# A change to a kernel

A Trainium2 kernel in raw Bass. Each change is traced through the code before it is run; then its result is given, and at the end why.

## The inputs

From the reference program:

~~~python
D_MODEL = 1024
BATCH = 1
SEQ = 512
DEPTH = 2
DEC_BATCH = 1
DEC_SEQ = 64
PAST_LEN = 128
CHUNK = 64
N_A = DEPTH // 2
N_B = DEPTH - N_A
RET_HEADS = 4
RET_DK = D_MODEL // RET_HEADS
RET_DV = 2 * RET_DK
RET_V = RET_HEADS * RET_DV
FOX_HEADS = 16
FOX_DH = D_MODEL // FOX_HEADS
FOX_W = FOX_HEADS * FOX_DH
D_FF = 2816
Q_BLOCK = 128
ROPE_BASE = 10000.0
EPS = 1e-6
kernel_name = "yoco_retention_fox_macaron_stream"
_drawn_inputs = setup_inputs
def setup_inputs(seed: int = 0) -> dict:
    key = jax.random.key(seed)
    ks = jax.random.split(key, 24)
    nrm = lambda k, shape, scale: jax.random.normal(k, shape, jnp.float32) * scale
    gain = lambda k, shape: 1.0 + 0.05 * jax.random.normal(k, shape, jnp.float32)
    return {
        'x_prompt': nrm(ks[0], (BATCH, SEQ, D_MODEL), 1.0),
        'x_sample': nrm(ks[1], (DEC_BATCH, DEC_SEQ, D_MODEL), 1.0),
        'state_ret': nrm(ks[2], (N_A, DEC_BATCH, RET_HEADS, RET_DK, RET_DV), 0.1),
        'cache_k': nrm(ks[3], (DEC_BATCH, PAST_LEN, FOX_HEADS, FOX_DH), 1.0),
        'cache_v': nrm(ks[4], (DEC_BATCH, PAST_LEN, FOX_HEADS, FOX_DH), 1.0),
        'cache_logf': jax.nn.log_sigmoid(3.0 + nrm(ks[5], (DEC_BATCH, PAST_LEN, FOX_HEADS), 1.0)),
        'ffn1_g': gain(ks[6], (DEPTH, D_MODEL)),
        'ffn1_w_in': nrm(ks[7], (DEPTH, D_MODEL, 2 * D_FF), D_MODEL ** -0.5),
        'ffn1_w_out': nrm(ks[8], (DEPTH, D_FF, D_MODEL), D_FF ** -0.5),
        'mix_g': gain(ks[9], (DEPTH, D_MODEL)),
        'ffn2_g': gain(ks[10], (DEPTH, D_MODEL)),
        'ffn2_w_in': nrm(ks[11], (DEPTH, D_MODEL, 2 * D_FF), D_MODEL ** -0.5),
        'ffn2_w_out': nrm(ks[12], (DEPTH, D_FF, D_MODEL), D_FF ** -0.5),
        'ret_w_in': nrm(ks[13], (N_A, D_MODEL, 2 * D_MODEL + 2 * RET_V), D_MODEL ** -0.5),
        'ret_gn_g': gain(ks[14], (N_A, RET_V)),
        'ret_w_out': nrm(ks[15], (N_A, RET_V, D_MODEL), RET_V ** -0.5),
        'kv_g': gain(ks[16], (D_MODEL,)),
        'fox_w_kvf': nrm(ks[17], (D_MODEL, 2 * FOX_W + FOX_HEADS), D_MODEL ** -0.5),
        'fox_b_f': jnp.linspace(1.0, 5.0, FOX_HEADS, dtype=jnp.float32) + nrm(ks[18], (FOX_HEADS,), 0.1),
        'fox_w_q': nrm(ks[19], (N_B, D_MODEL, FOX_W), D_MODEL ** -0.5),
        'fox_w_out': nrm(ks[20], (N_B, FOX_W, D_MODEL), FOX_W ** -0.5),
        'final_g': gain(ks[21], (D_MODEL,)),
    }
def setup_inputs(seed=0):
    import zlib
    import numpy as np
    out = dict(_drawn_inputs(seed))
    spreads = {}
    factors = {'state_ret': 6.378, 'cache_logf': 4.347}
    for name, (base, spread) in spreads.items():
        noise = np.random.default_rng([zlib.crc32(name.encode()), seed]).standard_normal(out[name].shape)
        drawn = base * np.exp(spread * noise) if base else spread * noise
        out[name] = __import__('jax').numpy.asarray(drawn.astype(out[name].dtype))
    for name, factor in factors.items():
        out[name] = (out[name] * factor).astype(out[name].dtype)
    return out
~~~

## The kernel

This version passes the check below. Parts that the changes do not touch are left out, as marked.

~~~python
from contextlib import ExitStack
import numpy as np
import concourse.bass as bass
from concourse import mybir
F32 = mybir.dt.float32
F32R = mybir.dt.float32r
BF16 = mybir.dt.bfloat16
I32 = mybir.dt.int32
ALU = mybir.AluOpType
ACT = mybir.ActivationFunctionType
AX_X = mybir.AxisListType.X
P = 128
D = 1024
KD = D // P
TP, TS = 512, 64
T = TP + TS
TA = T // 2
# ... lines 18 to 21 left out
FF_PARTS = [(0, 8), (8, 8), (16, 6)]
LAST = len(FF_PARTS) - 1
HEADS = 4
# ... lines 25 to 29 left out
RAW, SPLIT = 4, 2
DEEP = 4
SPREAD_AT = 6
SQUARES_AT = 4
TAIL_STEPS = 13
FFNS = ("ffn1_0", "ffn2_0", "ffn1_1", "ffn2_1")
QUADS = KD // 2
G11, S2, S1, S3, G12, S4, U22 = range(7)
ENTRY = [4, 5, 6, 0, 1, 2, 3]
# ... lines 39 to 45 stand in the diff
SOFF = [0, 128, 384, 768]
S_TILES = ((3, 1, 2, 0), (1, 3, 2, 0))
MAX_ORDER = ((1, 1), (0, 3), (0, 1), (0, 2), (0, 0), (1, 3), (1, 2), (1, 0))
S_SCORED = ({3: 2, 2: 5, 0: 5, 1: 3}, {1: 1, 3: 4, 2: 6, 0: 6})
S_PLACE = ({3: (2, 0), 2: (3, 0), 0: (3, 384), 1: (6, 0)}, {3: (4, 0), 2: (5, 0), 0: (5, 384), 1: (7, 0)})
# ... lines 51 to 55 left out
PT_PLACE = (((2, 0), (3, 0), (6, 0)), ((4, 0), (5, 0), (6, 256)))
# ... lines 57 to 59 left out
S_BANK_RET = [5, 7, 4, 6, 5]
# ... lines 61 to 64 left out
GN_STEPS = 2 * TT + 3 + 3 * 3
# ... lines 66 to 100 left out
def encoder(nc, A, O):
    sections, group0 = [], {}
    def ffn_sections(name):
        for part, (j0, n) in enumerate(FF_PARTS):
# ... lines 105 to 113 left out
    first, units_of, blocks, following, at = {}, {}, {}, {}, 0
    for n, (name, units, kt) in enumerate(sections):
        assert units % 4 == 0
        first[name], units_of[name], blocks[name] = at, units, kt
        then = sections[n + 1] if n + 1 < len(sections) else None
# ... lines 119 to 134 left out
    RET = first["ret"]
    RET_P = [RET, RET + 12, RET + 32, RET + 52]
    RET_O = [RET + 24, RET + 44, RET + 64, RET + 72]
# ... lines 138 to 149 left out
    with ExitStack() as ctx:
        def sem(name):
            return ctx.enter_context(nc.semaphore(name))
        base = nc.sbuf_base + (-nc.sbuf_base) % 64
        place = {"fixed": base}
        def sb(region, name, shape, dt=F32):
            size = int(np.prod(shape[1:])) * mybir.dt.size(dt)
            off = place[region]
            place[region] = off + size + (-size) % 32
            assert place[region] <= nc.sbuf_usable_end, (name, place[region])
            return nc.alloc_sbuf_tensor_at(name, list(shape), dt, offset=off)
# ... lines 161 to 167 left out
        ws = sb("fixed", "ws", [P, 4, 4, P])
# ... lines 169 to 171 left out
        rstd = sb("fixed", "rstd", [P, T])
# ... lines 173 to 191 left out
        acth = sb("ffn", "acth", [P, KD, T], F32R)
        actl = sb("ffn", "actl", [P, KD, T], F32R)
        place["tail"] = place["ffn"]
        p1, u2, u5 = [sb("ffn", n, [P, TA]) for n in ("p1", "u2", "u5")]
        place["entry"] = place["ffn"]
        gate = sb("ffn", "gate", [P, 2, T])
        up = sb("ffn", "up", [P, 2, T])
        xf = sb("entry", "xf", [P, 2, 2, T])
        assert place["entry"] == place["ffn"]
        mix = sb("ffn", "mix", [P, 2, 3, TA])
        xmh = sb("ffn", "xmh", [P, QUADS, 3, TA], F32R)
        xml = sb("ffn", "xml", [P, QUADS, 3, TA], F32R)
# ... lines 204 to 233 left out
        kvt = sb("kv", "kvt", [P, 2, T])
        kvtok = sb("kv", "kvtok", [P, 2, TT, P])
# ... lines 236 to 271 left out
        ssx = sb("io", "ssx", [P, TT])
# ... lines 273 to 278 stand in the diff
        def pair_psum(bank):
            end = 512 * (bank + 1)
            return ps[:, :, :].rearrange("p b c -> p (b c)")[:, end - TA:end - TA + T]
        kT_dram = nc.dram_tensor("kT_scratch", (D, T), F32, kind="Internal").ap()
        cum_dram = nc.dram_tensor("cum_scratch", (FOX_HEADS, T + PAST), F32, kind="Internal").ap()
        raw_ready = [sem(f"raw_ready{i}") for i in range(RAW)]
        pair_in = [sem(f"pair_in{i}") for i in range(RAW)]
        sums_ready = sem("sums_ready")
        fhi_ready = sem("fhi_ready")
        factor_ready = sem("factor_ready")
        made = sem("made")
        p1_ready = sem("p1_ready")
        stepped = sem("stepped")
        prod_ready = sem("prod_ready")
# ... lines 293 to 298 left out
        unit_done = sem("unit_done")
        taken = sem("taken")
# ... lines 301 to 320 left out
        diag_ready = sem("diag_ready")
# ... lines 322 to 328 stand in the diff
        rope_mul = sem("rope_mul")
# ... lines 330 to 357 left out
        sn_stored = sem("sn_stored")
        kvt_done = sem("kvt_done")
        x_free = sem("x_free")
        kvtok_ready = sem("kvtok_ready")
        kT_stored = [sem(f"kT_stored{i}") for i in range(2)]
        kv_stored = [sem(f"kv_stored{i}") for i in range(2)]
# ... lines 364 to 395 left out
        yt_done = sem("yt_done")
        ytok_ready = sem("ytok_ready")
# ... lines 398 to 412 left out
        def quarter(g, row, col):
            return raw[:, (2 * g + row) % RAW, :, :].rearrange("p (q r) n -> p r q n", r=2)[:, col, :, :]
# ... lines 415 to 433 left out
        def apart(eng):
            eng.wait_ge(setup, 1)
        @block.sync
        def _(sp):
# ... lines 438 to 444 stand in the diff
            def load_pair(g, row, src):
# ... lines 446 to 452 stand in the diff
            def tiles_of(w):
                return w.rearrange("(k p) (j n) -> j p k n", p=P, n=P)
            def ffn(w_in, w_out, name):
                w_in, w_out = tiles_of(w_in), tiles_of(w_out)
                for part, (j0, n) in enumerate(FF_PARTS):
                    g0, u1 = group0[name, part], first[f"{name}_out{part}"]
                    for i in range(n):
                        for row in range(2):
                            if g0 + i >= 2:
                                load_pair(g0 + i, row, w_in[j0 + i + KF * row])
                    for j in range(KD):
                        load(u1 + j, j, w_out[j][:, j0:j0 + n, :], n)
# ... lines 465 to 487 left out
            def ret_in_loads(u0, hd):
                tiles = [c0 + w * hd + c for c0, w in ((0, 2), (KD, 2), (2 * KD, 4), (4 * KD, 4)) for c in range(w)]
# ... lines 490 to 505 left out
            sp.wait_ge(cum_ready, 1)
            sp.dma_start(cum_dram, cumf[:, :]).then_inc(cum_stored, 16)
            ffn(A["ffn1_w_in"][1], A["ffn1_w_out"][1], "ffn1_1")
            q_w = tiles_of(A["fox_w_q"][0])
            for u in range(4):
                load(first["q"] + u, u, q_w[u], KD)
            for n in range(2):
# ... lines 513 to 519 stand in the diff
            sample_values = O["v_sample"][0].rearrange("n (t e) d -> t n (e d)", e=2)
            sums = cum_dram.rearrange("(t e) n -> t e n", e=2)
            def keys(t):
                b, got = t % 2, keys_in[t % 2]
                sp.dma_start(kTp[:, b, :], new_keys[t]).then_inc(got, 16)
                for e in range(2):
                    sp.dma_start(bias[:, b, e, :], sums[t][e:e + 1, 0:TP].to_broadcast((P, TP))).then_inc(got, 16)
# ... lines 527 to 554 left out
            for n, t in enumerate(TAIL_ORDER):
                sp.wait_ge(*((y_dve, TAIL_DVE.index(t) + 1) if t in TAIL_DVE else (y_act, TAIL_ACT.index(t) + 1)))
                out = O["y_prompt"][0, P * t:P * t + P, :] if t < 4 else O["y_sample"][0]
                sp.dma_start(out, ytok[0:ROWS[t], t, :]).then_inc(y_stored, 16)
            sp.wait_ge(y_stored, 16 * TT)
        def split_hi(act, u, q, s, kt):
# ... lines 561 to 567 stand in the diff
        def split_lo(dve, u, q, s, kt):
            dve.wait_ge(hi_ready, u + 1)
            nc.vector.tensor_tensor(slot(wl, s, kt), raw[:, s, 0:kt, :], slot(wh, s, kt).bitcast(F32),
                                    ALU.subtract).then_inc(lo_ready, 1)
# ... lines 572 to 581 stand in the diff
            if i in SUMS:
                act.wait_ge(sums_ready, 4 * g + SUMS.index(i) + 1)
            else:
# ... lines 585 to 594 stand in the diff
                def split_at(a):
                    kt = following[name] if last and a >= 4 else blocks[name]
                    if kt is not None:
                        split(eng, u0 + 4 * i + a, u0 // 4 + i + a // 4, a % 4, kt)
# ... lines 599 to 607 stand in the diff
                            split_at(3)
                        if after_first is not None:
                            after_first()
                    take(i, s)
            four(0, start=True)
            if n4 > 2:
                with eng.Fori(1, n4 - 1) as i:
                    four(i)
            four(n4 - 1, last=True)
        @block.scalar
        def _(act):
            n_x = [0]
            def x_tile(j, gain):
                n_x[0] += 1
                nc.scalar.activation(xh[:, j, :], h[:, j, :], ACT.Copy, scale=gains[:, gain + j:gain + j + 1]) \
                    .then_inc(xhi_ready, 1)
            def fetch(n, q, ready, plain=True, rows=range(2)):
                index = x_index[n, q, plain]
                for r in rows:
# ... lines 627 to 630 left out
                    gain = (G_FFN1, G_FFN2)[n % 2] + KD * (n // 2)
# ... lines 632 to 641 left out
            def ffn(name, gain, entry=None, between=None):
                for part, (j0, n) in enumerate(FF_PARTS):
                    g0, u1 = group0[name, part], first[f"{name}_out{part}"]
                    def activated(i):
                        act.wait_ge(prod_ready, g0 + i + 1)
                        nc.scalar.copy(acth[:, i, :], up[:, (g0 + i) % 2, :]).then_inc(act_hi, 1)
# ... lines 648 to 654 stand in the diff
                        for a in more:
                            factor_hi(act, a, G11)
                            factor_hi(act, a, S2)
                        if i == 0 and part == 0 and between is not None:
                            between()
                        if i == 1 and part == 0 and entry is not None:
                            entry()
# ... lines 662 to 672 stand in the diff
                    activated(n - 1)
                    split_hi(act, u1 + 1, u1 // 4, 1, n)
                    def take_out(i, s):
                        if part == LAST and gain is not None:
                            act.wait_ge(taken, u1 + 4 * i + s + 1)
# ... lines 678 to 684 stand in the diff
                    .then_inc(ytok_ready, 1)
                nc.scalar.copy(ytok[0:TS, 4, P * j:P * j + P], ps[0:TS, 5 + 2 * (j % 2), 0:P]).then_inc(ytok_ready, 1)
            for g0, name in ((G_FFN1, "ffn1_g"), (G_MIX, "mix_g"), (G_FFN2, "ffn2_g"), (G_GN, "ret_gn_g")):
                act.dma_start(grow[g0:g0 + 16, :], A[name].rearrange("l (k p) -> (l k) p", p=P)) \
                    .then_inc(grow_in if g0 != G_FFN1 else grow0_in, 16)
# ... lines 690 to 735 left out
            def head(hd):
                def ahead(u):
# ... lines 738 to 788 left out
                for f in range(4):
# ... lines 790 to 792 left out
                    nc.scalar.copy((ogh if hd < HEADS - 1 else ogh2)[:, f, :], ogt[:, f, :]).then_inc(ogh_ready, 1)
            for hd in range(HEADS):
                head(hd)
            for n in range(KD):
                u = RET_O[HEADS - 1] + n
# ... lines 798 to 805 stand in the diff
                if n % 2:
                    x_hi(1, n // 2)
            act.wait_ge(sp_stored, 16 * HEADS)
            ffn("ffn2_0", G_KV)
            def take_kv(n0):
                def take(i, s):
                    n = n0 + 4 * i + s
                    if n == 3:
                        act.wait_ge(fwp_ready, 2)
                        nc.scalar.copy(fwh[:, :, :], fwp[:, :, :]).then_inc(fwh_ready, 1)
                    if n == KD:
                        act.wait_ge(gate_step, GATE_ABS)
                        nc.scalar.activation(le[:, :], la[:, :], ACT.Exp, scale=-1.0).then_inc(exp_ready, 1)
                    if n >= 2:
                        act.wait_ge(kv_stored[s % 2], 32 * (n // 2))
                    if KD + 2 <= n < KD + 2 + QUADS:
                        fetch(2, n - KD - 2, lambda j: None, plain=False)
                        x_hi(2, n - KD - 2, plain=False)
                    if n == 2 * KD - 2:
                        for q in range(QUADS):
                            fetch(2, q, lambda j: None)
                            act.wait_ge(*((x_free, 2 * q + 2) if q < QUADS - 1 else (unit_done, first["ffn1_1_out0"])))
                            x_hi(2, q, turned=False)
                    act.wait_ge(kvt_done, n + 1)
                    nc.scalar.copy(kvtok[:, s % 2, 0:4, :], ps[:, 4 + 2 * (s % 2), :]
                                   .rearrange("p (i d) -> p i d", i=4)).then_inc(kvtok_ready, 1)
# ... lines 832 to 838 stand in the diff
                act.wait_ge(f_stored, 32)
                act.wait_ge(cum_stored, 16)
            ffn("ffn1_1", G_MIX + KD, kv_out)
            def ahead(u):
# ... lines 843 to 862 left out
            def copy_third(t, e):
                bank, c0 = PT_PLACE[e][2]
# ... lines 865 to 896 left out
            def take_fox(i, s):
                n = 4 * i + s
                fetch(3, n // 2, lambda j: act.wait_ge(taken, first["fox_out"] + j + 1), rows=(n % 2,))
                if n % 2:
# ... lines 901 to 907 stand in the diff
            act.wait_ge(tail_step, TAIL_STEPS)
# ... lines 909 to 913 left out
        def _(dve):
            n_x, n_norm, n_newton = [0], [0], [0]
            def x_tile(j, gain):
                n_x[0] += 1
                dve.wait_ge(xhi_ready, n_x[0])
                nc.vector.scalar_tensor_tensor(xl[:, j, :], h[:, j, :], gains[:, gain + j:gain + j + 1],
                                               xh[:, j, :].bitcast(F32), ALU.mult, ALU.subtract).then_inc(x_ready, 1)
# ... lines 921 to 968 left out
            def take_rstd(bank=4):
                dve.wait_ge(spread, n_norm[0])
                nc.vector.tensor_copy(rstd[:, :], pair_psum(bank)).then_inc(rstd_ready, 1)
                dve.wait_ge(rstd_ready, n_norm[0])
# ... lines 973 to 978 stand in the diff
                                               ALU.mult, ALU.add).then_inc(taken, 1)
# ... lines 980 to 986 stand in the diff
                if j >= 2:
# ... lines 988 to 990 left out
            def ffn(name, gain, roots=None, scales=None, entry=None):
                for part, (j0, n) in enumerate(FF_PARTS):
# ... lines 993 to 999 stand in the diff
                        g, b = g0 + i, (g0 + i) % 2
                        dve.wait_ge(act_hi, g + 1)
                        nc.vector.tensor_tensor(actl[:, i, :], up[:, b, :], acth[:, i, :].bitcast(F32),
                                                ALU.subtract).then_inc(act_ready, 1)
                    for i in range(n):
                        g, b = g0 + i, (g0 + i) % 2
                        more = [g + 1] if i < n - 1 else []
                        norm = part == 0 and i == 0
# ... lines 1008 to 1014 stand in the diff
                        dve.wait_ge(p1_ready, g + 1)
                        if g:
                            dve.wait_ge(stepped, STEPS * g)
                        nc.vector.tensor_tensor(u2[:, :], bank(S2), p1[:, :], ALU.add).then_inc(stepped, 1)
# ... lines 1019 to 1032 left out
                        for a in more:
                            factor_lo(dve, a, S1)
                            factor_lo(dve, a, S3)
                        if i == 1 and part == 0 and entry is not None:
# ... lines 1037 to 1061 stand in the diff
                            factor_lo(dve, a, U22)
                    gated(n - 1)
                    activated(n - 1)
                    split_lo(dve, u1 + 1, None, 1, n)
                    def take_out(i, s):
# ... lines 1067 to 1074 stand in the diff
            def turned_odd(q):
                dve.wait_ge(xt_ready, 2 * q + 2)
# ... lines 1077 to 1079 left out
            x_mix(0, 0)
# ... lines 1081 to 1086 stand in the diff
            x_lo(0, 1)
            factor_lo(dve, 0, S3)
# ... lines 1089 to 1093 left out
            factor_lo(dve, 0, S4)
            factor_lo(dve, 0, U22)
# ... lines 1096 to 1101 stand in the diff
            nc.vector.tensor_copy(trib[:, :], const[:, C_TRI:C_TRI + P]).then_inc(masks_ready, 1)
            nc.vector.tensor_copy(trisb[:, :], const[:, C_TRIS:C_TRIS + TS]).then_inc(masks_ready, 1)
            def head(hd):
                u0 = RET_P[hd]
                def take_own(hd, u, s):
                    def scaled(out, factor):
# ... lines 1108 to 1202 left out
                g0, n = GN_STEPS * hd, 0
# ... lines 1204 to 1249 left out
            for n in range(KD):
                u = RET_O[HEADS - 1] + n
# ... lines 1252 to 1259 stand in the diff
                    x_lo(1, n // 2)
            ffn("ffn2_0", G_KV, lambda: token_rstd(7), lambda: take_rstd(6))
# ... lines 1262 to 1302 left out
            def take_kv(u0, n0):
                def take(i, s):
# ... lines 1305 to 1331 left out
                            x_lo(2, q, turned=False)
# ... lines 1333 to 1339 stand in the diff
                dve.wait_ge(f_stored, 32)
                dve.wait_ge(cum_stored, 16)
            ffn("ffn1_1", G_MIX + KD, entry=kv_out)
            def take_q(n, place):
                dve.wait_ge(unit_done, first["q"] + n + 1)
# ... lines 1345 to 1349 left out
            def max_heads(t):
                dve.wait_ge(keys_in[t % 2], 16 * KEY_LOADS * (t // 2 + 1))
                for e, i in MAX_ORDER:
                    dve.wait_ge(qk_done, 7 * t + S_SCORED[e][i])
                    bank, c0 = S_PLACE[e][i]
# ... lines 1355 to 1359 left out
            def normalise_head(t, e):
# ... lines 1361 to 1363 left out
                for i in range(4):
                    p = sc[:, e, SOFF[i]:SOFF[i] + KEYS[i]]
                    scaled = nc.vector.tensor_scalar(p, p, rinv[:, 4 * e + i:4 * e + i + 1], None, ALU.mult)
# ... lines 1367 to 1408 left out
            def take_fox(i, s):
                n = 4 * i + s
                take_h(first["fox_out"] + n, s, n, 1.0, None, DEEP)
# ... lines 1412 to 1418 stand in the diff
            def tail(instruction):
# ... lines 1420 to 1423 left out
            nc.vector.tensor_scalar(tv[:, 0:4], ps[:, 0, 0:4], 1.0 / D, EPS, ALU.mult, ALU.add).then_inc(tail_step, 1)
# ... lines 1425 to 1435 left out
                nc.vector.tensor_scalar(o, o, ty[0:ROWS[t], t:t + 1], None, ALU.mult).then_inc(y_dve, 1)
# ... lines 1437 to 1450 stand in the diff
                        out = sq if j else ssq
                        nc.gpsimd.tensor_tensor(out[:, :], h[:, j, :], h[:, j, :], ALU.mult).then_inc(sq_step, 1)
                        n_sq[0] += 1
                        pool.wait_ge(sq_step, n_sq[0])
                    else:
                        pool.wait_ge(hsq_ready, j - squared + 1)
                        square = hsq[:, j - squared, :]
                    if j:
                        add = nc.gpsimd.tensor_tensor(ssq[:, :], ssq[:, :], square, ALU.add)
                        if j < tiles - 1:
                            add.then_inc(sq_step, 1)
                            n_sq[0] += 1
                            pool.wait_ge(sq_step, n_sq[0])
# ... lines 1464 to 1508 stand in the diff
            state_s = O["state_ret_sample"][0, 0].rearrange("h (c p) e -> h p c e", p=P)
# ... lines 1510 to 1512 left out
            def rope(hd, a):
                pool.wait_ge(taken, RET_P[hd] + 2 * a + 2)
# ... lines 1515 to 1544 left out
            for hd in range(HEADS - 1):
                rope(hd + 1, 0)
                store_states(hd)
# ... lines 1548 to 1557 stand in the diff
            keys_out = kT_dram.rearrange("(t p) n -> t p n", p=P)
# ... lines 1559 to 1586 stand in the diff
                pool.wait_ge(kv_stored[n], 32 * KD)
            pool.wait_ge(f_stored, 32)
        @block.tensor
        def _(pe):
# ... lines 1591 to 1612 left out
            n_x, n_norm, n_act = [0], [1], [0]
            def x_arrives():
                n0 = n_x[0]
# ... lines 1616 to 1630 left out
            def factor_block(n, g, b, i, q):
# ... lines 1632 to 1635 left out
                for m, (w, x) in enumerate(terms):
                    mm = nc.tensor.matmul(out, w, x, start=i < G12 and q == 0 and m == 0, stop=q == QUADS - 1 and m == 2,
                                          skip_group_check=i in (G12, S4, U22))
# ... lines 1639 to 1653 stand in the diff
                    for q in range(QUADS):
                        factor_block(n, g, b, i, q)
            def factors(name, part, norm=False, arrives=None, midway=None):
                n, g0, groups = FFNS.index(name), group0[name, part], FF_PARTS[part][1]
# ... lines 1658 to 1676 left out
                def second(i):
# ... lines 1678 to 1681 left out
                    if i == S1 and norm:
                        pe.wait_ge(rstd_ready, n_norm[0])
                group(n, g0 + 1, 1, waits=second)
                with pe.Fori(1, groups // 2) as a:
                    for b in range(2):
                        group(n, g0 + 2 * a + b, b)
            def settled(name, part, u):
# ... lines 1689 to 1694 stand in the diff
                    before_unit(j)
                    unit(u0 + j, j % 4, kt, mh, ml, arrives if j == 0 else None, DEEP)
            def last_out(name, n0, n):
# ... lines 1698 to 1721 left out
            def ffn(name, norm=True, arrives=None, midway=None):
                for part, (j0, n) in enumerate(FF_PARTS):
                    factors(name, part, norm and part == 0, arrives if part == 0 else None, midway if part == 0 else None)
                    n0 = n_act[0]
                    n_act[0] += n
                    if name == "ffn2_1" and part == LAST:
                        last_out(f"{name}_out{part}", n0, n)
                    else:
                        units(f"{name}_out{part}", acth, actl, lambda k: pe.wait_ge(act_ready, n0 + k + 1),
                              lambda j: settled(name, part, j))
# ... lines 1732 to 1755 left out
            def head(hd):
                def output(n, hd):
                    u = RET_O[hd] + n
                    last = hd == HEADS - 1
# ... lines 1760 to 2078 left out
~~~

## The check

Each version is built for the chip and then run in the instruction-level simulator with its race detector on. The run must end, and the outputs must be finite and agree with the reference within bounds. A version can fail by a data race, a semaphore race, a deadlock, NaN or inf, wrong values, a read of memory that it has not written, or a refusal by the build. The simulator fills memory that was never written with NaN and refuses most reads of bytes that still belong to an earlier tile.

## Change 1, to the kernel above

~~~diff
--- before.py
+++ after.py
@@ -39,7 +39,7 @@
 RING = 7
 BANK = [0, 1, 2, 3, 0, 2, 3]
 SUMS = [S1, S2, S3, S4]
-STEPS = 7
+FACTORS, STEPS = 7, 5
 TT = 5
 ROWS = [P, P, P, P, TS]
 KEYS = [128 * (i + 1) for i in range(4)]
@@ -273,6 +273,7 @@
         ytok = sb("tail", "ytok", [P, TT, D])
         yT = sb("tail", "yT", [P, 2, T])
         sq7 = sb("tail", "sq7", [P, T])
+        y7 = sb("tail", "y7", [P, 2, T])
         ps = ctx.enter_context(nc.psum_tensor("ps", [P, 8, 512], F32))
         def unit_psum(s, ring=2):
             return pair_psum(2 * (s % ring))
@@ -322,7 +323,9 @@
         spread = sem("spread")
         rstd_ready = sem("rstd_ready")
         silu_ready = sem("silu_ready")
-        rsilu_ready = sem("rsilu_ready")
+        gate1_ready = sem("gate1_ready")
+        gate_ready = sem("gate_ready")
+        scaled = sem("scaled")
         act_hi = sem("act_hi")
         act_ready = sem("act_ready")
         head_in = sem("head_in")
@@ -438,7 +441,7 @@
             def load(u, s, src, kt):
                 g = closing.get(u - u % 4, None) if isinstance(u, int) else None
                 if g is not None:
-                    sp.wait_ge(factor_ready, STEPS * (g - 2 + u % 4 // 2) + (U22 + u % 2))
+                    sp.wait_ge(factor_ready, FACTORS * (g - 2 + u % 4 // 2) + (U22 + u % 2))
                 else:
                     sp.wait_ge(lo_ready, u - RAW + 1)
                 sp.dma_start(raw[:, s % RAW, 0:kt, :], src).then_inc(raw_ready[s % RAW], 16)
@@ -446,7 +449,7 @@
                 s = (2 * g + row) % RAW
                 units = next((opening[a] for a in (g, g - 1) if a in opening), None)
                 if units is None:
-                    sp.wait_ge(factor_ready, STEPS * (g - 2) + U22 + row)
+                    sp.wait_ge(factor_ready, FACTORS * (g - 2) + U22 + row)
                 elif units:
                     sp.wait_ge(lo_ready, units - RAW + s + 1)
                 sp.dma_start(raw[:, s, :, :], src).then_inc(pair_in[s], 16)
@@ -513,7 +516,7 @@
                 sp.wait_ge(kT_stored[n], 16 * KD // 2)
                 sp.wait_ge(kv_stored[n], 32 * KD)
             sp.wait_ge(cum_stored, 16)
-            sp.wait_ge(unit_done, first["q"])
+            sp.wait_ge(taken, first["q"])
             new_keys = kT_dram.rearrange("(t p) n -> t p n", p=P)
             old_values = A["cache_v"][0].rearrange("n (t e) d -> t n (e d)", e=2)
             prompt_values = O["v_prompt"][0].rearrange("(i p) (t e) d -> t p i (e d)", p=P, e=2)
@@ -561,7 +564,7 @@
             act.wait_ge(raw_ready[s], 16 * q + 16)
             g = closing.get(u - u % 4, None) if isinstance(u, int) and u % 4 < SPLIT else None
             if g is not None:
-                act.wait_ge(made, STEPS * (g - 1) + (G12 if u % 4 == 0 else U22) + 1)
+                act.wait_ge(made, FACTORS * (g - 1) + (G12 if u % 4 == 0 else U22) + 1)
             else:
                 act.wait_ge(unit_done, u - SPLIT + 1)
             nc.scalar.copy(slot(wh, s, kt), raw[:, s, 0:kt, :]).then_inc(hi_ready, 1)
@@ -572,10 +575,10 @@
         def factor_hi(act, g, i):
             units = opening.get(g)
             if units is None:
-                act.wait_ge(made, STEPS * (g - 1) + i + 1)
+                act.wait_ge(made, FACTORS * (g - 1) + i + 1)
             elif units:
                 if i < S3:
-                    act.wait_ge(made, STEPS * g)
+                    act.wait_ge(made, FACTORS * g)
                     act.wait_ge(unit_done, units - KD + 1)
                 else:
                     act.wait_ge(unit_done, units - (1 if i < S4 else 0))
@@ -585,10 +588,34 @@
                 act.wait_ge(pair_in[(2 * g + (i == U22)) % RAW], 16 * (g // 2 + 1))
             nc.scalar.copy(entry(wh, i), source(g, i)).then_inc(fhi_ready, 1)
         def factor_lo(dve, g, i):
-            dve.wait_ge(fhi_ready, STEPS * g + i + 1)
+            dve.wait_ge(fhi_ready, FACTORS * g + i + 1)
             nc.vector.tensor_tensor(entry(wl, i), source(g, i), entry(wh, i).bitcast(F32), ALU.subtract) \
                 .then_inc(factor_ready, 1)
-        def section(eng, name, split, take, after_first=None, ahead=None, factor=None):
+        def weight_sums(dve, g, which):
+            a11, a12, a21, a22 = [quarter(g, row, col) for row in range(2) for col in range(2)]
+            s1, s2, s3, s4 = [ws[:, n, :, :] for n in range(4)]
+            for n in which:
+                if n == 0:
+                    dve.wait_ge(pair_in[(2 * g) % RAW], 16 * (g // 2 + 1))
+                    dve.wait_ge(pair_in[(2 * g + 1) % RAW], 16 * (g // 2 + 1))
+                if g:
+                    dve.wait_ge(factor_ready, FACTORS * (g - 1) + SUMS[n] + 1)
+                if n != 2:
+                    dve.wait_ge(sums_ready, 4 * g + n)
+                out, in0, in1, op = ((s1, a21, a22, ALU.add), (s2, s1, a11, ALU.subtract),
+                                     (s3, a11, a21, ALU.subtract), (s4, a12, s2, ALU.subtract))[n]
+                nc.vector.tensor_tensor(out, in0, in1, op).then_inc(sums_ready, 1)
+        def lead_lo(dve, g, which):
+            if which == 0:
+                weight_sums(dve, g, range(4))
+            for f in ((G11, S2, S1), (S3, G12), (S4, U22))[which]:
+                factor_lo(dve, g, f)
+            if which == 2:
+                weight_sums(dve, g + 1, range(4))
+        def lead_hi(act, g, which):
+            for f in ((G11, S2, S1), (S3, G12), (S4, U22))[which]:
+                factor_hi(act, g, f)
+        def section(eng, name, split, take, after_first=None, ahead=None, lead=None):
             u0, n4 = first[name], units_of[name] // 4
             then = next((g for g, u in opening.items() if u == u0 + units_of[name]), None)
             def four(i, last=False, start=False):
@@ -599,9 +626,8 @@
                 for s in range(4):
                     if not (start and ahead and s == 1):
                         split_at(s + 2)
-                    if last and s and factor is not None and then is not None:
-                        for f in ((G11, S2, S1), (S3, G12), (S4, U22))[s - 1]:
-                            factor(eng, then, f)
+                    if last and s and lead is not None and then is not None:
+                        lead(eng, then, s - 1)
                     if start and s == 0:
                         if ahead:
                             ahead()
@@ -648,7 +674,7 @@
                     for i in range(n):
                         g = g0 + i
                         more = [g + 1] if i < n - 1 else []
-                        act.wait_ge(made, STEPS * g + G11 + 1)
+                        act.wait_ge(made, FACTORS * g + G11 + 1)
                         if g:
                             act.wait_ge(stepped, STEPS * (g - 1) + 1)
                         nc.scalar.copy(p1[:, :], ps[:, 4 * (g % 2) + BANK[G11], 0:TA]).then_inc(p1_ready, 1)
@@ -662,11 +688,18 @@
                         if i:
                             activated(i - 1)
                         for a in more:
-                            for f in (S1, S3, G12, S4):
+                            for f in (S1, S3):
+                                factor_hi(act, a, f)
+                        act.wait_ge(made, FACTORS * g + G12 + 1)
+                        if g >= 2:
+                            act.wait_ge(prod_ready, g - 1)
+                        nc.scalar.copy(gate[:, g % 2, 0:TA], ps[:, 4 * (g % 2) + BANK[G12], 0:TA]).then_inc(gate1_ready, 1)
+                        for a in more:
+                            for f in (G12, S4):
                                 factor_hi(act, a, f)
                         if not more:
                             split_hi(act, u1, u1 // 4, 0, n)
-                        act.wait_ge(stepped, STEPS * g + 6)
+                        act.wait_ge(gate_ready, g + 1)
                         nc.scalar.activation(gate[:, g % 2, :], gate[:, g % 2, :], ACT.Silu).then_inc(silu_ready, 1)
                         for a in more:
                             factor_hi(act, a, U22)
@@ -678,7 +711,7 @@
                             x_tile(4 * i + s, gain)
                         if part == LAST and gain is None and 4 * i + s >= 2:
                             token_major(4 * i + s - 2)
-                    section(act, f"{name}_out{part}", split_hi, take_out, factor=factor_hi)
+                    section(act, f"{name}_out{part}", split_hi, take_out, lead=lead_hi)
             def token_major(j):
                 act.wait_ge(yt_done, j + 1)
                 nc.scalar.copy(ytok[:, 0:4, P * j:P * j + P], ps[:, 4 + 2 * (j % 2), :].rearrange("p (i d) -> p i d", i=4)) \
@@ -798,8 +831,7 @@
                 if n < KD - 2:
                     split_hi(act, u + 2, (u + 2) // 4, (u + 2) % 4, ret_blocks(u + 2))
                 if n >= KD - 3:
-                    for f in ((G11, S2, S1), (S3, G12), (S4, U22))[n - KD + 3]:
-                        factor_hi(act, group0["ffn2_0", 0], f)
+                    lead_hi(act, group0["ffn2_0", 0], n - KD + 3)
                 fetch(1, n // 2, lambda j: act.wait_ge(taken, RET_O[HEADS - 1] + j + 1), rows=(n % 2,))
                 if n >= KD // 2:
                     nc.scalar.activation(hsq[:, n - KD // 2, :], h[:, n, :], ACT.Square).then_inc(hsq_ready, 1)
@@ -832,7 +864,7 @@
                     nc.scalar.copy(kvtok[0:TS, s % 2, 4, :], ps[0:TS, 5 + 2 * (s % 2), 0:P]).then_inc(kvtok_ready, 1)
                 return take
             section(act, "k", split_hi, take_kv(0))
-            section(act, "v", split_hi, take_kv(KD), factor=factor_hi)
+            section(act, "v", split_hi, take_kv(KD), lead=lead_hi)
             def kv_out():
                 for n in range(2):
                     act.wait_ge(kv_stored[n], 32 * KD)
@@ -901,7 +933,7 @@
                     if n >= APART:
                         act.wait_ge(unit_done, first["fox_out"] + KD)
                     x_hi(3, n // 2)
-            section(act, "fox_out", split_hi, take_fox, factor=factor_hi)
+            section(act, "fox_out", split_hi, take_fox, lead=lead_hi)
             ffn("ffn2_1", None)
             for j in range(KD - 2, KD):
                 token_major(j)
@@ -973,6 +1005,18 @@
             def make_rstd():
                 token_rstd()
                 take_rstd()
+            n_scaled = [0]
+            def take_scaled(u, s, j, gain, ring, held=up):
+                dve.wait_ge(unit_done, u + 1)
+                if n_scaled[0] >= 2:
+                    dve.wait_ge(taken, u - 1)
+                y = held[:, n_scaled[0] % 2, :]
+                n_scaled[0] += 1
+                nc.vector.scalar_tensor_tensor(y, unit_psum(s, ring), 0.5, rstd[:, :], ALU.mult, ALU.mult).then_inc(scaled, 1)
+                dve.wait_ge(scaled, n_scaled[0])
+                nc.vector.tensor_tensor(h[:, j, :], h[:, j, :], y, ALU.add).then_inc(taken, 1)
+                if gain is not None:
+                    x_tile(j, gain)
             def take_h(u, s, j, scale, gain, ring=2):
                 dve.wait_ge(unit_done, u + 1)
                 nc.vector.scalar_tensor_tensor(h[:, j, :], unit_psum(s, ring), scale, h[:, j, :],
@@ -980,7 +1024,7 @@
                 if gain is not None:
                     x_tile(j, gain)
             def take_last(u, j, s):
-                take_h(u, s, j, 0.5, None)
+                take_scaled(u, s, j, None, 2, y7)
                 dve.wait_ge(taken, u + 1)
                 if j == KD - 1:
                     nc.vector.tensor_tensor(sq7[:, :], h[:, j, :], h[:, j, :], ALU.mult).then_inc(sq7_ready, 1)
@@ -993,7 +1037,7 @@
                     g0, u1 = group0[name, part], first[f"{name}_out{part}"]
                     def gated(i):
                         g, b = g0 + i, (g0 + i) % 2
-                        dve.wait_ge(rsilu_ready, g + 1)
+                        dve.wait_ge(silu_ready, g + 1)
                         dve.wait_ge(stepped, STEPS * (g + 1))
                         nc.vector.tensor_tensor(up[:, b, :], up[:, b, :], gate[:, b, :], ALU.mult).then_inc(prod_ready, 1)
                     def activated(i):
@@ -1008,7 +1052,7 @@
                         def bank(f):
                             return ps[:, 4 * b + BANK[f], 0:TA]
                         def made_to(f):
-                            dve.wait_ge(made, STEPS * g + f + 1)
+                            dve.wait_ge(made, FACTORS * g + f + 1)
                         for a in more:
                             factor_lo(dve, a, G11)
                         made_to(S2)
@@ -1037,25 +1081,22 @@
                             entry()
                         if i:
                             activated(i - 1)
+                        for a in more:
+                            factor_lo(dve, a, G12)
+                        if i < n - 2:
+                            weight_sums(dve, g + 2, range(3))
+                        if not more:
+                            split_lo(dve, u1, None, 0, n)
                         if norm and scales is not None:
-                            for a in more:
-                                factor_lo(dve, a, G12)
                             scales()
-                        made_to(G12)
+                        made_to(S4)
                         if g >= 2:
                             dve.wait_ge(prod_ready, g - 1)
-                        nc.vector.tensor_tensor(gate[:, b, 0:TA], bank(G12), rstd[:, 0:TA], ALU.mult).then_inc(stepped, 1)
-                        if not (norm and scales is not None):
-                            for a in more:
-                                factor_lo(dve, a, G12)
-                        if not more:
-                            split_lo(dve, u1, None, 0, n)
-                        made_to(S4)
                         nc.vector.tensor_tensor(gate[:, b, TA:T], bank(S4), u2[:, :], ALU.add).then_inc(stepped, 1)
-                        dve.wait_ge(stepped, STEPS * g + 5)
-                        nc.vector.tensor_tensor(gate[:, b, TA:T], gate[:, b, TA:T], rstd[:, TA:T], ALU.mult).then_inc(stepped, 1)
                         for a in more:
                             factor_lo(dve, a, S4)
+                        if i < n - 2:
+                            weight_sums(dve, g + 2, range(3, 4))
                         made_to(U22)
                         nc.vector.tensor_tensor(up[:, b, 0:TA], bank(U22), u2[:, :], ALU.add).then_inc(stepped, 1)
                         for a in more:
@@ -1067,8 +1108,8 @@
                         if part == LAST and gain is None:
                             take_last(u1 + 4 * i + s, 4 * i + s, s)
                         else:
-                            take_h(u1 + 4 * i + s, s, 4 * i + s, 0.5, gain if part == LAST else None, DEEP)
-                    section(dve, f"{name}_out{part}", split_lo, take_out, factor=factor_lo)
+                            take_scaled(u1 + 4 * i + s, s, 4 * i + s, gain if part == LAST else None, DEEP)
+                    section(dve, f"{name}_out{part}", split_lo, take_out, lead=lead_lo)
             nc.vector.memset(ones[:, :], 1.0).then_inc(setup, 1)
             nc.vector.memset(nv[:, :], 1.0).then_inc(setup, 1)
             nc.vector.memset(ssx[:, :], 1.0).then_inc(setup, 1)
@@ -1081,6 +1122,7 @@
             factor_lo(dve, 0, G11)
             x_lo(0, 0)
             x_mix(0, 1)
+            weight_sums(dve, 0, range(4))
             factor_lo(dve, 0, S2)
             factor_lo(dve, 0, S1)
             turned_odd(2)
@@ -1096,6 +1138,7 @@
             x_lo(0, 3)
             dve.wait_ge(gains_ready, 2)
             dve.wait_ge(h0_act, QUADS)
+            weight_sums(dve, 1, range(4))
             ffn("ffn1_0", G_MIX, token_rstd, lambda: take_rstd(6))
             dve.wait_ge(const_in, 16 * 3)
             nc.vector.tensor_copy(idb[:, :], ident).then_inc(masks_ready, 1)
@@ -1252,8 +1295,10 @@
                 if n < KD - 2:
                     split_lo(dve, u + 2, None, (u + 2) % 4, ret_blocks(u + 2))
                 if n >= KD - 3:
-                    for f in ((G11, S2, S1), (S3, G12), (S4, U22))[n - KD + 3]:
-                        factor_lo(dve, group0["ffn2_0", 0], f)
+                    if n == KD - 3:
+                        dve.wait_ge(sn_stored, 16 * HEADS)
+                        dve.wait_ge(unit_done, RET_O[HEADS - 1] + 1)
+                    lead_lo(dve, group0["ffn2_0", 0], n - KD + 3)
                 take_h(u, n, n, 1.0, None, DEEP)
                 if n % 2:
                     x_mix(1, n // 2)
@@ -1333,7 +1378,7 @@
                 return take
             section(dve, "k", split_lo, take_kv(first["k"], 0), make_rstd)
             gate_rows()
-            section(dve, "v", split_lo, take_kv(first["v"], KD), factor=factor_lo)
+            section(dve, "v", split_lo, take_kv(first["v"], KD), lead=lead_lo)
             def kv_out():
                 for n in range(2):
                     dve.wait_ge(kv_stored[n], 32 * KD)
@@ -1412,7 +1457,7 @@
                 if n % 2:
                     x_mix(3, n // 2)
                     x_lo(3, n // 2)
-            section(dve, "fox_out", split_lo, take_fox, factor=factor_lo)
+            section(dve, "fox_out", split_lo, take_fox, lead=lead_lo)
             nc.vector.memset(tv[:, :], 1.0).then_inc(tail_step, 1)
             ffn("ffn2_1", None, lambda: token_rstd(7), lambda: take_rstd(6))
             n_tail = [1]
@@ -1437,14 +1482,10 @@
         @block.gpsimd
         def _(pool):
             n_sq, n_norm = [0], [1]
-            def sum_squares(ready, tiles=KD, squared=KD, then=None):
+            def sum_squares(ready, tiles=KD, squared=KD):
                 if n_norm[0] > 1:
                     pool.wait_ge(msum_ready, n_norm[0] - 1)
                 for j in range(tiles):
-                    if then is not None and j == KD // 2 + 1:
-                        weight_sums(then, range(4))
-                    if then is not None and j == KD - 1:
-                        weight_sums(then + 1, range(2))
                     square = sq[:, :]
                     if j < squared:
                         ready(j)
@@ -1464,45 +1505,19 @@
                         else:
                             add.then_inc(ssq_ready, 1)
                             n_norm[0] += 1
-                if then is not None:
-                    weight_sums(then + 1, range(2, 4))
-            def weight_sums(g, which):
-                a11, a12, a21, a22 = [quarter(g, row, col) for row in range(2) for col in range(2)]
-                s1, s2, s3, s4 = [ws[:, n, :, :] for n in range(4)]
-                for n in which:
-                    if n == 0:
-                        pool.wait_ge(pair_in[(2 * g) % RAW], 16 * (g // 2 + 1))
-                        pool.wait_ge(pair_in[(2 * g + 1) % RAW], 16 * (g // 2 + 1))
-                    if g:
-                        pool.wait_ge(factor_ready, STEPS * (g - 1) + SUMS[n] + 1)
-                    if n % 2:
-                        pool.wait_ge(sums_ready, 4 * g + n)
-                    out, in0, in1, op = ((s1, a21, a22, ALU.add), (s2, s1, a11, ALU.subtract),
-                                         (s3, a11, a21, ALU.subtract), (s4, a12, s2, ALU.subtract))[n]
-                    nc.gpsimd.tensor_tensor(out, in0, in1, op).then_inc(sums_ready, 1)
             def h_taken(u0):
                 return lambda j: pool.wait_ge(taken, u0 + j + 1)
-            def ffn(name, begun=False):
+            def ffn(name):
                 for part, (j0, n) in enumerate(FF_PARTS):
                     g0 = group0[name, part]
-                    if part or not begun:
-                        weight_sums(g0, range(4))
-                        weight_sums(g0 + 1, range(4))
-                    for i in range(n):
-                        g = g0 + i
-                        if i < n - 2:
-                            weight_sums(g + 2, range(3))
-                        if i == 0:
-                            pool.wait_ge(rstd_ready, n_norm[0])
-                        pool.wait_ge(silu_ready, g + 1)
+                    if part == 0:
+                        pool.wait_ge(rstd_ready, n_norm[0])
+                    for g in range(g0, g0 + n):
+                        pool.wait_ge(gate1_ready, g + 1)
+                        pool.wait_ge(stepped, STEPS * g + 4)
                         nc.gpsimd.tensor_tensor(gate[:, g % 2, :], gate[:, g % 2, :], rstd[:, :], ALU.mult) \
-                            .then_inc(rsilu_ready, 1)
-                        if i < n - 2:
-                            weight_sums(g + 2, range(3, 4))
-                if name == "ffn1_1":
-                    sum_squares(h_taken(first[f"{name}_out{LAST}"]))
-                else:
-                    sum_squares(h_taken(first[f"{name}_out{LAST}"]), KD - 1 if name == "ffn2_1" else KD)
+                            .then_inc(gate_ready, 1)
+                sum_squares(h_taken(first[f"{name}_out{LAST}"]), KD - 1 if name == "ffn2_1" else KD)
             ffn("ffn1_0")
             state = A["state_ret"][0, 0].rearrange("h (c p) e -> h p c e", p=P)
             state_p = O["state_ret_prompt"][0, 0].rearrange("h (c p) e -> h p c e", p=P)
@@ -1548,10 +1563,9 @@
                 rope(hd + 1, 1)
                 decayed_queries(hd + 1)
             store_states(HEADS - 1)
-            pool.wait_ge(sn_stored, 16 * HEADS)
-            pool.wait_ge(unit_done, RET_O[HEADS - 1] + 1)
-            sum_squares(h_taken(RET_O[HEADS - 1]), squared=KD // 2, then=group0["ffn2_0", 0])
-            ffn("ffn2_0", begun=True)
+            pool.wait_ge(taken, RET_O[HEADS - 1] + SQUARES_AT + 1)
+            sum_squares(h_taken(RET_O[HEADS - 1]), squared=KD // 2)
+            ffn("ffn2_0")
             pool.wait_ge(unit_done, first["k"])
             pool.dma_start(fw[:, :, :], A["fox_w_kvf"][:, 2 * D:].rearrange("(k p) h -> p k h", p=P)).then_inc(fw_in, 16)
             pool.dma_start(clf[:, :], A["cache_logf"][0]).then_inc(fw_in, 16)
@@ -1559,28 +1573,20 @@
             for name, n0 in (("k", 0), ("v", KD)):
                 out_p = O[f"{name}_prompt"][0].rearrange("(i p) (t e) d -> t p i (e d)", p=P, e=2)
                 out_s = O[f"{name}_sample"][0].rearrange("n (t e) d -> t n (e d)", e=2)
-                def tile_out(t, b):
-                    if name == "k":
+                with pool.Fori(0, KD // 2) as i:
+                    for b in range(2):
+                        t = 2 * i + b
+                        if name == "k":
+                            apart(pool)
+                            pool.wait_ge(taken, first["k"] + t + 1)
+                            pool.dma_start(keys_out[t], kvt[:, b, :]).then_inc(kT_stored[b], 16)
                         apart(pool)
-                        pool.wait_ge(taken, first["k"] + t + 1)
-                        pool.dma_start(keys_out[t], kvt[:, b, :]).then_inc(kT_stored[b], 16)
-                    apart(pool)
-                    pool.wait_ge(kvtok_ready, 2 * (n0 + t) + 2)
-                    pool.dma_start(out_p[t], kvtok[:, b, 0:4, :]).then_inc(kv_stored[b], 16)
-                    pool.dma_start(out_s[t], kvtok[0:TS, b, 4, :]).then_inc(kv_stored[b], 16)
-                if name == "k":
-                    with pool.Fori(0, KD // 2) as i:
-                        for b in range(2):
-                            tile_out(2 * i + b, b)
-                else:
-                    for t in range(KD):
-                        tile_out(t, t % 2)
-                        if t == 2:
-                            weight_sums(group0["ffn1_1", 0], range(4))
-            weight_sums(group0["ffn1_1", 0] + 1, range(4))
-            ffn("ffn1_1", begun=True)
-            sum_squares(h_taken(first["fox_out"]), then=group0["ffn2_1", 0])
-            ffn("ffn2_1", begun=True)
+                        pool.wait_ge(kvtok_ready, 2 * (n0 + t) + 2)
+                        pool.dma_start(out_p[t], kvtok[:, b, 0:4, :]).then_inc(kv_stored[b], 16)
+                        pool.dma_start(out_s[t], kvtok[0:TS, b, 4, :]).then_inc(kv_stored[b], 16)
+            ffn("ffn1_1")
+            sum_squares(h_taken(first["fox_out"]))
+            ffn("ffn2_1")
             pool.wait_ge(sp_stored, 16 * HEADS)
             pool.wait_ge(sn_stored, 16 * HEADS)
             for n in range(2):
@@ -1639,15 +1645,15 @@
                 if q == QUADS - 1:
                     mm.then_inc(made, 1)
             def factor_arrives(g, i):
-                pe.wait_ge(factor_ready, STEPS * g + i + 1)
+                pe.wait_ge(factor_ready, FACTORS * g + i + 1)
                 if not (isinstance(g, int) and g < 2) and i in (G11, S1, S3):
-                    pe.wait_ge(stepped, STEPS * (g - 2) + {G11: 4, S1: 5, S3: 7}[i])
+                    pe.wait_ge(*((gate1_ready, g - 1) if i == G11 else (stepped, STEPS * (g - 2) + (4 if i == S1 else 5))))
                 if i == G12:
                     pe.wait_ge(p1_ready, g + 1)
                 if i in (S4, U22):
                     pe.wait_ge(stepped, STEPS * g + (2 if i == S4 else 3))
             def group(n, g, b, begin=0, waits=None):
-                for i in range(begin, STEPS):
+                for i in range(begin, FACTORS):
                     factor_arrives(g, i)
                     if waits is not None:
                         waits(i)
@@ -1689,6 +1695,7 @@
                 g = group0[name, part] + FF_PARTS[part][1]
                 if u < 4:
                     pe.wait_ge(stepped, STEPS * (g - 1 + u // 2))
+                    pe.wait_ge(gate1_ready, g - 1 + u // 2)
             def units(name, mh, ml, arrives, before_unit):
                 u0, kt = first[name], blocks[name]
                 for j in range(KD):
~~~

### Trace

1. Hunks in order.
- `FACTORS, STEPS = 7, 5`: splits one constant. `made`, `factor_ready`, `fhi_ready` count 7 a group, `stepped` counts 5.
- `y7` [P,2,T] in region "tail".
- `rsilu_ready` goes; `gate1_ready`, `gate_ready`, `scaled` come.
- `load`, `load_pair`, `split_hi`, `factor_hi`, `factor_lo`: renamed constant.
- SP before the keys: `taken` replaces `unit_done` at `first["q"]`.
- `weight_sums` moves from GpSimd to VectorE (`raw`, `ws`, `sums_ready`); `lead_lo`/`lead_hi` wrap the opening factors.
- ScalarE copies G12 from PSUM to `gate[:, g % 2, 0:TA]`; GpSimd multiplies `gate` by `rstd`; then Silu.
- `take_scaled`: PSUM times 0.5 times `rstd` into `up` or `y7`, then added to `h`.
- VectorE `ffn`: two steps dropped.
- Retention output: `sn_stored` and `unit_done` waits move to VectorE; GpSimd waits `taken` RET_O+5.
- GpSimd `ffn`, `sum_squares` and key/value stores simplified.
- PE: `factor_arrives`, `group`, `settled` use new counts.

2. Algebra. The old product was up · (silu(gate · rstd) · rstd). The new one is up · silu(gate · rstd), with `rstd` applied after the output matmul. `rstd` is per token, and tokens are the matmul's columns, so it commutes with the contraction. All three parts go through `take_scaled` or `take_last`. `rstd` is rewritten by `take_rstd` only, inside part 0 of a norm group and in `make_rstd` on the same engine, outside these sections. For `ffn1_1` the value from the "k" section remains. The values hold.

3. Does `stepped` really make 5? In the old code Silu waited for `STEPS * g + 6`, and the in-place multiply waited for +5, which was the S4 add. Thus G12 was step 4, the multiply 6, U22 7, leaving steps 1 to 3 for `u2` and the unseen lines. The new order is 1, 2, 3, S4 add 4, U22 5. GpSimd waits for `STEPS * g + 4`, the S4 add; PE still waits +2 for S4 and +3 for U22. The counts agree.

4. PSUM reuse, BANK = [0,1,2,3,0,2,3]. G11 of g overwrites the bank 0 that ScalarE copied in g-2: `(gate1_ready, g - 1)` is exactly that copy. S1 takes bank 2 after step 4, the S4 add; S3 takes bank 3 after step 5, U22. Is S2's bank 1 now unguarded, since G11 no longer waits for a step of g-2? Its reader is step 1, and PE itself waited for step 2 of g-2 before that group's S4. That closes it. `settled`: with g = g0+n even, units 0 and 1 use banks 0 to 3, held by g-2, and wait `stepped` 5(g-1) and `gate1_ready` g-1; units 2 and 3 wait for 5g and g. Correct.

5. The gate chain. ScalarE's copy waits `made` 7g+5 and `prod_ready` g-1, so the product of g-2 has read that slot. VectorE's half waits the same. GpSimd waits on both halves, Silu on `gate_ready`, `gated` on `silu_ready`. GpSimd touches only SBUF here, as the Trainium skill's PSUM page requires. `xf` aliases `gate` and `up`: could ScalarE now overwrite `xf` while VectorE still mixes from it? G12 of the first group has contracted every q, so all mixed operands had been made before `made` reached that value.

6. Cycle test inside a group. First trip g=0: ScalarE copies p1, makes G11, S2, S1, S3 of group 1, copies G12, makes G12 and S4, then waits `gate_ready` 1. VectorE reaches the S4 add after `factor_lo(1, G12)`, `weight_sums(2, range(3))` and `scales()`. The first needs the high half made before ScalarE's wait; the second needs `pair_in` of group 2, whose load waits `factor_ready` 6 or 7, already reached; the third needs the PE's spread, whose site is left out, but its bank reuse waits only in the second group. GpSimd then needs `rstd_ready` and step 4. No later VectorE act is needed. A middle trip g=4 waits `factor_ready` 35+3, 35+2, 35+4 for sums of group 6; G12 of group 5 has brought it to 40. The last sum waits 41, after `factor_lo(a, S4)`. At i = n-2 and n-1 no sums are made, and sums g0 to g0+n-1 are complete. For the last trip `split_lo` depends on `split_hi`, which ScalarE issues before its wait.

7. `ws` reuse. n=0 waits 4g, so s2(g-1) has read s1; n=1 waits for s1, and n=3 waits for s3 and so for s2. n=2 depends on `raw` and its own former reader, covered by `factor_ready`. The VectorE page warns that program order does not protect a read after write; the dependent sums have waits.

8. Openings. At s=1 of the last four, `split_at(3)` precedes the lead, so `lo_ready` equals `units`. Pair loads for `then` wait `units`-3 and `units`-2, for the next group `units`-1 and `units`: satisfied. ScalarE makes G11 first, then waits for sums that VectorE issues before its first `factor_lo`. Retention: at n=5, `split_lo` of u+2 has covered all eight. At the start, VectorE issues `weight_sums(0)` after `x_lo(0, 0)` and `x_mix(0, 1)`; a cycle would come if ScalarE made S2 before its high half of x. Those ScalarE lines are left out, so this rests open.

9. `take_scaled`. `scaled` is waited before `y` is read; `taken` u-1 closes the unit u-2 add before `y` is rewritten. A section has 8 units, n4 = 2, no Fori, so the Python parity is static. The first write into `up` waits `unit_done`, whose matmul needed every `act_ready`, so both readers of `up` are done. In the next part, does a step overwrite `up` before the last add reads it? The unseen steps' waits cannot be quoted, so this stays open here. One PSUM input, two SBUF inputs at partition 0: legal.

10. `y7` place. From the tail base: `ytok` 20480, `yT` 4608, `sq7` 2304, so `y7` is 27392 to 32000. `xmh` spans 19584 to 33408. Its last readers are PE factor matmuls, before the final units; `unit_done` covers them. `ytok` reaches over `up`, which is why the last part uses `y7`.

11. Foreign users of `up`. SP now waits `taken` before key loads. GpSimd's `fw` loads follow `sum_squares`, which waited all takes. Head loads on SP after `ffn1_0` are left out.

12. GpSimd's retention sums. `sn_stored` is no longer waited there: `taken` RET_O+5 covers units 0 to 4, while VectorE's wait sits before unit 5. Whether `sq` or `ssq` share bytes with the states is left out. The moved wait guards `ws`; ScalarE writes `hsq` without it in the same stretch. No printed line shows a conflict. `n_norm` runs 1, 2, 3, 4, 5, 6 as before.

13. Weighing. No printed line breaks a count, an order or an operand rule. The riskiest new access is `y` in `up`, closed on entry by `unit_done` and between uses by `taken` u-1; the remaining risk is in omitted aliases and the startup order. The forecast is a pass.

Verdict before the run: it passes the check (chance of passing: 73 in 100).

### Result

The version passed the check. It also gave the right result on a Trainium2 chip.

## Why change 1 passed

A near version failed with a data race:

~~~text
RaceCondition: Single-core race (core 0)
WRITE(ytok_149) without proper synchronization with prior op READ(up_84) which is DVE instruction #2891, but this WRITE is only synchronized with DVE instructions through #2888.
Prior Instruction I-12109 : DVE TensorTensor wait:S[scaled]>=90 out=[dt.float32@h_49_set+576:[[4608, 128], [1, 576]]] in=[dt.float32@h_49_set+576:[[4608, 128], [1, 576]], dt.float32@up_84_set+576:[[1152, 128], [1, 576]]] op=AluOpType.add  update:S[taken]++1
Current Instruction I-5374 : ACT TensorCopy wait:S[yt_done]>=1 out=[dt.float32@ytok_149_set:[[5120, 128], [1024, 4], [1, 128]]] in=[dt.float32@ps_set+2048:[[4096, 128], [1, 512]]]  update:S[ytok_ready]++1
~~~

From that version to this one:

~~~diff
--- before.py
+++ after.py
@@ -274,4 +274,5 @@
         yT = sb("tail", "yT", [P, 2, T])
         sq7 = sb("tail", "sq7", [P, T])
+        y7 = sb("tail", "y7", [P, 2, T])
         ps = ctx.enter_context(nc.psum_tensor("ps", [P, 8, 512], F32))
         def unit_psum(s, ring=2):
@@ -1006,9 +1007,9 @@
                 take_rstd()
             n_scaled = [0]
-            def take_scaled(u, s, j, gain, ring):
+            def take_scaled(u, s, j, gain, ring, held=up):
                 dve.wait_ge(unit_done, u + 1)
                 if n_scaled[0] >= 2:
                     dve.wait_ge(taken, u - 1)
-                y = up[:, n_scaled[0] % 2, :]
+                y = held[:, n_scaled[0] % 2, :]
                 n_scaled[0] += 1
                 nc.vector.scalar_tensor_tensor(y, unit_psum(s, ring), 0.5, rstd[:, :], ALU.mult, ALU.mult).then_inc(scaled, 1)
@@ -1024,5 +1025,5 @@
                     x_tile(j, gain)
             def take_last(u, j, s):
-                take_scaled(u, s, j, None, 2)
+                take_scaled(u, s, j, None, 2, y7)
                 dve.wait_ge(taken, u + 1)
                 if j == KD - 1:
~~~

The easiest place to break is the product held by `take_scaled` in the last part. From the "tail" base, `p1`, `u2` and `u5` take 3456 bytes, `gate` runs to 8064 and `up` to 12672, while `ytok` covers 0 to 20480. ScalarE's `token_major(0)` writes `ytok` after only `act.wait_ge(yt_done, j + 1)`, while later units' adds are still running.

The near version kept those products in `up`. Its message shows this: the add that waits `scaled` 90 is unit 1 of the last part (72 + 16 + 2), reading `up_84_set+576`, slot 1, bytes 10368 to 12672. ACT's copy waits `yt_done` 1 and is ordered only through DVE #2888, but the read is #2891. The fourth row that the copy writes, 12288 to 12800, lands on that slot.

`take_scaled(u, s, j, None, 2, y7)` moves the products to `y7`, at 27392 to 32000, past `ytok`, `yT` and `sq7`. What lies beneath is `xmh`, whose factor matmuls finish before `unit_done`. The earlier parts may keep `up`, since `ytok` is not yet being written. The rule, that a write over aliased bytes must be ordered after each read of them, is in the message; the overlap is in the code.

The trace in hindsight. The forecast was right. Step 10 decided it: `ytok` reaches over `up`, and `y7` lies beyond it; its bytes recount correctly. It did not spell out the unordered pair, `yt_done` against a later unit's add. Step 13 ranked `y` in `up` riskiest; the near run points to the last part's store.

Step 5, "VectorE's half waits the same": it waits `made_to(S4)`, 7g+6, against 7g+5 on ScalarE; `prod_ready` is the same.

Left-out lines carried part of steps 6 (the spread), 8 (startup order), 9 (unseen steps), 11 (head loads) and 12 (aliases of `sq`, `ssq`). The pass settles the deadlock and simulator race doubts there. The result also reports the right answer on a chip.

To carry over. When a change gives a buffer a later use, lay out every region that aliases it and check that each write through another name is ordered after the last new read, not merely after an earlier unit's signal.
